# A change to a kernel

A Trainium2 kernel in raw Bass. Each change is traced through the code before it is run; then its result is given, and at the end why.

## The inputs

From the reference program:

~~~python
D_MODEL = 1024
BATCH = 1
SEQ = 512
DEPTH = 2
N_MIXERS = 4
HEAD_DIM = 64
N_HEADS = D_MODEL // HEAD_DIM
SWA_KV_HEADS = 4
SWA_WINDOW = 128
SWA_BLOCK = 128
NSA_KV_GROUPS = 2
NSA_CMP_LEN = 32
NSA_CMP_STRIDE = 16
NSA_SEL_LEN = 64
NSA_TOPK = 8
NSA_WINDOW = 512
NSA_QBLOCK = 64
NSA_FORCE_BONUS = 1.0e4
GLA_HEADS = 4
GLA_DK = D_MODEL // 2
GLA_DV = D_MODEL
GLA_GATE_RANK = 16
GLA_TAU = 16.0
GLA_CHUNK = 64
POOL_WINDOWS = (2, 4, 8, 16)
POOL_GROUP = D_MODEL // 4
MEM_LEN = 256
XATTN_HEADS = 4
FFN_DIM = 2816
DN_ALPHA = (2 * DEPTH) ** 0.25
DN_BETA = (8 * DEPTH) ** -0.25
LN_EPS = 1e-5
NEG_INF = -1e30
SWA_IN = N_HEADS * HEAD_DIM + 2 * SWA_KV_HEADS * HEAD_DIM
NSA_IN = N_HEADS * HEAD_DIM + 6 * NSA_KV_GROUPS * HEAD_DIM + 3 * N_HEADS
GLA_IN = 2 * GLA_DK + 2 * GLA_DV + GLA_GATE_RANK
kernel_name = 'hybrid_interleaved_deepnorm_macaron_block'
~~~

The reference program's inputs, by name, type and shape:

~~~text
x: float32 [1, 512, 1024]
mem: float32 [1, 256, 1024]
ln_g: float32 [2, 4, 1024]
ln_b: float32 [2, 4, 1024]
ffn1_w_gate: float32 [2, 1024, 2816]
ffn1_w_up: float32 [2, 1024, 2816]
ffn1_w_down: float32 [2, 2816, 1024]
ffn2_w_gate: float32 [2, 1024, 2816]
ffn2_w_up: float32 [2, 1024, 2816]
ffn2_w_down: float32 [2, 2816, 1024]
xattn_w_q: float32 [2, 1024, 1024]
xattn_w_kv: float32 [2, 1024, 2048]
xattn_w_o: float32 [2, 1024, 1024]
swa_w_in: float32 [1, 1024, 1536]
swa_sinks: float32 [1, 16]
swa_w_out: float32 [1, 1024, 1024]
nsa_w_in: float32 [1, 1024, 1840]
nsa_cmp_pos: float32 [1, 2, 32, 64]
nsa_cmp_w1: float32 [1, 2, 32, 64, 64]
nsa_cmp_w2: float32 [1, 2, 64, 64]
nsa_w_out: float32 [1, 1024, 1024]
gla_w_in: float32 [0, 1024, 3088]
gla_w_gate2: float32 [0, 16, 512]
gla_b_gate: float32 [0, 512]
gla_norm_g: float32 [0, 256]
gla_w_out: float32 [0, 1024, 1024]
pool_w: float32 [0, 4, 256, 256]
pool_scale: float32 [0, 1024]
~~~

## The kernel

This version passes the check below. Parts that the changes do not touch are left out, as marked.

~~~python
from contextlib import ExitStack
import numpy as np
import concourse.bass as bass
from concourse import mybir
ALU = mybir.AluOpType
ACT = mybir.ActivationFunctionType
AX = mybir.AxisListType
F32 = mybir.dt.float32
F32R = mybir.dt.float32r
I32 = mybir.dt.int32
P = 128
D = 1024
KC = D // P
SEQ = 512
NT = SEQ // P
MEM = 256
MT = MEM // P
DEPTH = 2
HEADS = 16
FFN = 2816
FPARTS = (8, 7, 7)
NCMP = SEQ // 16 - 1
CL = 32
EPS = 1e-5
ALPHA = (2 * DEPTH) ** 0.25
MASKED = -1.0e34
SLOTS = 4
SLAB = KC * P
NLN = 4 * DEPTH
MEM_FILL = {0: (0, 0, 8), 1: (0, 8, 8), 2: (1, 0, 4), 3: (1, 4, 4), 4: (1, 8, 4), 5: (1, 12, 4)}
FILL_BANKS = (2, 3, 6, 7)
assert sum(FPARTS) * P == FFN
class Stage:
    def __init__(self, kind, s0, n, x=None, part=None, nf=None, h0=None, w=None, ln=None, first=None, last=None,
                 of=None):
        self.kind, self.s0, self.n, self.x, self.part, self.nf, self.h0 = kind, s0, n, x, part, nf, h0
        self.w, self.ln, self.first, self.last, self.of = w, ln, first, last, of
        self.id = self.sem = None
class Unit:
    def __init__(self, u, b, half, head, br, i, keys, g, first, last):
        self.u, self.b, self.half, self.head, self.br = u, b, half, head, br
        self.i, self.keys, self.g, self.first, self.last = i, keys, g, first, last
class Group:
    def __init__(self, g, br, b, half, head, first):
        self.g, self.br, self.b, self.half, self.head, self.first = g, br, b, half, head, first
        self.last = first
class Block:
    def __init__(self, b, first):
        self.b, self.first, self.last, self.groups = b, first, first, 0
class Turn:
    def __init__(self, kind):
        self.kind, self.units, self.groups, self.blocks = kind, [], [], []
        self.heads = self.n = self.ng = self.nb = 0
def kv_slabs(kind):
    if kind == "swa":
        return [("v", 0), ("v", 1), ("k", 0), ("k", 1)]
    return [("k", 2), ("k", 3), ("v", 0), ("v", 1), ("g", 2), ("k", 0), ("k", 1)]
def head_pairs(kind):
    if kind == "swa":
        return [(i, i + 4) if e == 0 else (8 + i, 12 + i) for i in range(4) for e in range(2)]
    return [(c, c + 8) for c in range(8)]
def plan():
    stages, chunks = [], []
    def stage(kind, sizes, **more):
        stages.append(Stage(kind, len(chunks), len(sizes), **more))
        chunks.extend(sizes)
    def memory(ln):
        if ln in MEM_FILL:
            layer, c0, n = MEM_FILL[ln]
            stage("mem", [KC] * n, h0=c0, w=(layer, 0), ln=ln)
    ln = 0
    def ffn(layer, which, ln):
        for part, nf in enumerate(FPARTS):
            h0 = sum(FPARTS[:part])
            stage("up", [KC] * (2 * nf), x=ln, part=part, nf=nf, h0=h0, w=(layer, which))
            stage("out", [nf] * KC, part=part, nf=nf, h0=h0, ln=ln, w=(layer, which),
                  first=part == 0, last=part == len(FPARTS) - 1, of="ffn")
        memory(ln)
# ... lines 79 to 81 left out
        kind = "swa" if layer == 0 else "nsa"
# ... lines 83 to 87 left out
        stage("att_x", [KC] * KC, x=ln, w=(layer, 0))
        stage("out", [KC] * KC, part=0, nf=KC, ln=ln, first=True, last=True, of="x", w=(layer, 0))
        memory(ln)
        ln += 1
        ffn(layer, 2, ln)
        ln += 1
    return stages, chunks
def attention_units(kind):
    T = Turn(kind)
    nblocks = 2 if kind == "x" else 4
    for b in range(nblocks):
        block = Block(b, len(T.units))
        for half in ((0,) if kind == "x" else (0, 1)):
            head = b if kind == "x" else 2 * b + half
            for br in (("cmp", "sel", "win") if kind == "nsa" else (kind,)):
                if br == "cmp":
                    tiles = [(0, None)]
                elif br in ("sel", "win"):
                    tiles = [(i, list(range(i + 1))) for i in range(NT)]
                elif br == "swa":
                    tiles = [(i, [k for k in (i - 1, i) if k >= 0]) for i in range(NT)]
                else:
                    tiles = [(i, list(range(MT))) for i in range(NT)]
                for n, (i, keys) in enumerate(tiles):
                    if n == 0 or kind == "x":
                        T.groups.append(Group(g=len(T.groups), br=br, b=b, half=half, head=head,
                                                        first=len(T.units)))
                    g = T.groups[-1]
                    g.last = len(T.units)
                    T.units.append(Unit(u=len(T.units), b=b, half=half, head=head, br=br, i=i,
                                                   keys=keys, g=g.g, first=n == 0, last=n == len(tiles) - 1))
        block.last = len(T.units) - 1
        block.groups = len(T.groups)
        T.blocks.append(block)
    T.heads = nblocks if kind == "x" else 2 * nblocks
    T.n, T.ng, T.nb = len(T.units), len(T.groups), nblocks
    return T
def build(nc, io):
    stages, chunks = plan()
    total = len(chunks)
    with ExitStack() as ctx:
        def sb(name, shape, dt=F32):
            return ctx.enter_context(nc.sbuf_tensor(name, shape, dt))
        def sem(name):
            return ctx.enter_context(nc.semaphore(name))
# ... lines 133 to 135 left out
        h_hi = sb("h_hi", [P, 12, SEQ], F32R)
        h_lo = sb("h_lo", [P, 12, SEQ], F32R)
# ... lines 138 to 178 left out
        ident = sb("ident", [P, P])
# ... lines 180 to 194 left out
        sums = small[:, 80:112]
        bank = [ctx.enter_context(nc.psum_tensor(f"bank{i}", [P, 512], F32)) for i in range(8)]
        B_OT, B_PV, B_S, B_T, B_MU, B_VAR = 1, 2, 4, 6, 4, 5
        B_OUT = 6
        raw_landed = [sem(f"raw_landed{i}") for i in range(SLOTS)]
        hi_ready = sem("hi_ready")
        lo_ready = sem("lo_ready")
        slab_done = sem("slab_done")
        x_ready = [sem(f"x_ready{n}") for n in range(NLN)]
        x_in = sem("x_in")
        cleared = sem("cleared")
        x_hi0 = sem("x_hi0")
        consts_in = sem("consts_in")
        pool_set = sem("pool_set")
        iota_done = sem("iota_done")
        dist_f = sem("dist_f")
        dist_ready = sem("dist_ready")
        mem_in = sem("mem_in")
        mem_rounded = sem("mem_rounded")
# ... lines 214 to 221 left out
        for n, st in enumerate(stages):
# ... lines 223 to 241 left out
        def fill_banks(st, values):
            return sum(m.n // 2 for m in stages[:st.id] if m.kind == "mem" and (m.h0 >= KC) == values)
        def memory_out(pe, st):
            if fill_banks(st, False):
                pe.wait_ge(mem_k_evac, fill_banks(st, False))
            if fill_banks(st, True):
                pe.wait_ge(mem_v_evac, fill_banks(st, True))
        def prior(st, kind=None):
            return next(s for s in reversed(stages[:st.id]) if kind is None or s.kind == kind)
        block = ctx.enter_context(nc.Block())
        def raw_count(base, i):
            return 16 * (base // SLOTS + 1) + 16 * i
        @block.sync
        def _(sp):
            def load(base, i, src):
                if base >= SLOTS:
                    sp.wait_ge(lo_ready, base - SLOTS + 1 + SLOTS * i)
                slot = base % SLOTS
                sp.dma_start(w_raw[slot][:, 0:src.shape[-1]], src).then_inc(raw_landed[slot], 16)
# ... lines 261 to 278 left out
            for j in range(KC):
                sp.wait_ge(ln["xf"], KC * final.ln + j + 1)
                sp.dma_start(io["out"][:, j, :], x[:, j, :]).then_inc(out_done, 16)
            sp.wait_ge(out_done, 16 * KC)
        @block.gpsimd
        def _(pool):
            pool.memset(ident[:], 0.0).then_inc(pool_set, 1)
            pool.memset(ones[:], 1.0 / D).then_inc(pool_set, 1)
            pool.memset(eps[:], EPS).then_inc(pool_set, 1)
# ... lines 288 to 303 left out
            pool.affine_select(out=cd, in_=cd, compare_op=ALU.is_ge, fill=MASKED, base=-31,
                               pattern=[[128, NT], [-16, 32]], channel_multiplier=1).then_inc(dist_ready, 1)
            pool.affine_select(out=dist[:, 640:896], in_=dist[:, 640:896], compare_op=ALU.is_ge, fill=MASKED,
                               base=128, pattern=[[-1, 256]], channel_multiplier=1).then_inc(dist_ready, 1)
# ... lines 308 to 310 left out
            def split(base, i, n):
                slot = base % SLOTS
                pool.wait_ge(hi_ready, base + 1 + SLOTS * i)
                pool.tensor_tensor(w_lo[slot][:, 0:n * P], w_raw[slot][:, 0:n * P],
                                   w_hi[slot][:, 0:n * P].bitcast(F32), ALU.subtract).then_inc(lo_ready, 1)
            s = 0
            while s < total:
# ... lines 318 to 328 left out
        def _(act):
            def round_slab(base, i=0):
                if base >= total:
                    return
                slot = base % SLOTS
                act.wait_ge(raw_landed[slot], raw_count(base, i))
                if base >= SLOTS:
                    act.wait_ge(slab_done, base - SLOTS + 1 + SLOTS * i)
                act.activation(w_hi[slot][:], w_raw[slot][:], ACT.Copy).then_inc(hi_ready, 1)
            act.dma_start(x[:], io["x"]).then_inc(x_in, 16)
            act.dma_start(lng[:], io["ln_g"]).then_inc(consts_in, 16)
            act.dma_start(lnb[:], io["ln_b"]).then_inc(consts_in, 16)
            act.dma_start(sinks[:], io["sinks"]).then_inc(consts_in, 16)
            act.dma_start(mem_raw, io["mem"]).then_inc(mem_in, 16)
            act.wait_ge(x_in, 16)
            for k in range(KC):
                act.activation(x_hi[:, k, :], x[:, k, :], ACT.Copy).then_inc(x_hi0, 1)
            for s in range(SLOTS - 1):
                round_slab(s)
            def up(st):
                z = st.sem
                def gate(base, i, p, q):
                    round_slab(base + 3, i)
                    act.wait_ge(slab_done, base + 1 + SLOTS * i)
                    if st.part or q >= 2:
                        act.wait_ge(z["hidden"], st.h0 + p - 1)
                    act.activation(gated[q % 2], bank[2 * (q % 2)][:], ACT.Silu).then_inc(z["gated"], 1)
                    round_slab(base + 4, i)
                def hi(p, q):
                    act.wait_ge(z["hidden"], st.h0 + p + 1)
                    act.activation(h_hi[:, bass.ds(p, 1), :].rearrange("p a t -> p (a t)"), hidden[q % 2],
                                   ACT.Copy).then_inc(z["hhi"], 1)
                lead = 2 - st.nf % 2
                for p in range(lead):
                    gate(st.s0 + 2 * p, 0, p, p)
                    if p:
                        hi(p - 1, p - 1)
                with act.Fori(0, (st.nf - lead) // 2) as i:
                    for k in range(2):
                        q = lead + k
                        gate(st.s0 + 2 * q, i, q + 2 * i, q)
                        hi(q - 1 + 2 * i, q - 1)
                hi(st.nf - 1, st.nf - 1)
            def out(st):
                if st is final:
                    for k in range(3, KC):
                        round_slab(st.s0 + k)
                else:
                    with act.Fori(0, 2) as i:
                        for k in range(4):
                            round_slab(st.s0 + k + 3, i)
                if st.last:
                    norm(st)
            def norm(st):
                c0 = KC * st.ln
                fill = MEM_FILL[st.ln][2] if st.ln in MEM_FILL else 0
                f0 = st.s0 + st.n
                if fill:
                    round_slab(f0 + 3)
                for j in range(KC):
                    act.wait_ge(ln["dev"], c0 + j + 1)
                    if j >= 4:
                        act.wait_ge(ln["var"], c0 + j - 3)
                    act.activation(square[j % 4], x[:, j, :], ACT.Square).then_inc(ln["sq"], 1)
                act.wait_ge(ln["var"], c0 + KC)
                act.activation(std, bank[B_VAR][:], ACT.Sqrt, bias=eps[:, 0:1]).then_inc(ln["std"], 1)
                for j in range(KC):
                    if j % 2 == 0 and 4 + j // 2 < min(fill + 3, 8):
                        round_slab(f0 + 4 + j // 2)
                    act.wait_ge(ln["norm"], c0 + j + 1)
                    b = lnb[:, st.ln, j:j + 1]
                    if st is not final:
                        act.activation(x_hi[:, j, :], x[:, j, :], ACT.Identity, bias=b)
                    act.activation(x[:, j, :], x[:, j, :], ACT.Identity, bias=b).then_inc(ln["xf"], 1)
            def memory(st):
                for k in range(1, st.n):
                    if k >= 4 and k + 4 < st.n + 3:
                        round_slab(st.s0 + k + 4)
                    if k % 2 == 0:
                        continue
                    act.wait_ge(slab_done, st.s0 + k + 1)
                    c = st.h0 + k - 1
                    if c < KC:
                        act.activation(memkT[:, c:c + 2, :].rearrange("p c m -> p (c m)"), bank[FILL_BANKS[k // 2]][:],
                                       ACT.Copy).then_inc(mem_k_evac, 1)
                    else:
                        act.activation(feat[k // 2], bank[FILL_BANKS[k // 2]][:],
                                       ACT.Copy).then_inc(mem_v_feat, 1)
            def kv(st):
                z = st.sem
                if st.kind == "kv_nsa":
                    act.wait_ge(x_ready[st.x], KC)
                    act.wait_ge(mem_v_tr, fill_banks(st, True))
                    for half in range(2):
                        r = slice(64 * half, 64 * half + 64)
                        act.dma_start(cw1[r], io["cmp_w1"]).then_inc(cmp_in, 16)
                        act.dma_start(cw2[r], io["cmp_w2"]).then_inc(cmp_in, 16)
                        act.dma_start(cpos[r], io["cmp_pos"]).then_inc(cmp_in, 16)
                for n, (what, m) in enumerate(kv_slabs(st.kind[3:])):
                    round_slab(st.s0 + n + 3)
                    act.wait_ge(slab_done, st.s0 + n + 1)
                    dst = keysT[:, m, :] if what == "k" else (feat if st.kind == "kv_swa" else feat_nsa)[m]
                    act.activation(dst, bank[n % 4][:], ACT.Copy).then_inc(z["aevac"], 1)
                if st.kind == "kv_nsa":
                    act.wait_ge(z["tr"], 3)
# ... lines 434 to 438 left out
                    act.wait_ge(z["c2"], 1)
                    act.activation(kcmpT, bank[6][:, 0:NCMP], ACT.Copy).then_inc(z["c2e"], 1)
                    act.wait_ge(z["c2"], 2)
                    for half in range(2):
                        act.activation(vcmp[:, 64 * half:64 * half + 64], bank[7 - 4 * half][0:NCMP, 0:64],
                                       ACT.Copy).then_inc(z["c2e"], 1)
            def attention(st):
                z = st.sem
                kind = st.kind[4:]
                T = attention_units(kind)
# ... lines 449 to 452 left out
                def q_evac(b, i):
                    for n in range(nslab):
                        c = nslab * b.b + n
                        round_slab(st.s0 + c + 3, i)
                        act.wait_ge(slab_done, st.s0 + c + 1 + SLOTS * i)
                        act.activation(qs[b.b % 2][:, n, :], bank[0][:], ACT.Copy,
                                       scale=1 / 16 if kind == "x" else 0.125).then_inc(z["q"], 1)
                def bias(h, i):
                    if h >= 2:
                        last = max(u.u for u in T.units if u.head == h - 2)
                        act.wait_ge(z["add"], last + 1 + T.n * i)
                    act.activation(biasb[h % 2][:, 0:span.stop - span.start], dist[:, span], ACT.Copy,
                                   scale=slopes[:, bass.ds(h + T.heads * i, 1)]).then_inc(z["bias"], 1)
                def softmax_exp(u, i):
                    act.wait_ge(z["nm"], u.u + 1 + T.n * i)
# ... lines 468 to 483 left out
                def sink(g, i):
                    h = T.groups[g].head
                    act.activation(sinkexp[:, 4 * (g % 4):4 * (g % 4) + 4], negm[:, 4 * (g % 4):4 * (g % 4) + 4],
                                   ACT.Exp, bias=sinks[:, bass.ds(h + T.heads * i, 1)]).then_inc(z["sink"], 1)
                def probT_evac(u, i):
                    act.wait_ge(z["t"], u.u + 1 + T.n * i)
                    if u.u >= 2:
                        act.wait_ge(z["pv"], u.u - 1 + T.n * i)
                    if u.br == "cmp":
                        act.activation(probT[u.u % 2][0:NCMP, :], bank[B_T + u.u % 2][0:NCMP, :],
                                       ACT.Copy).then_inc(z["pt"], 1)
                    else:
                        w = P * len(u.keys)
                        act.activation(probT[u.u % 2][:, 0:w], bank[B_T + u.u % 2][:, 0:w], ACT.Copy).then_inc(z["pt"], 1)
                def out_hi(b, i):
                    for n in range(nslab):
                        c = nslab * b.b + n
                        act.wait_ge(z["ot"], c + 1 + SLOTS * i)
                        act.activation(h_hi[:, bass.ds(c + SLOTS * i, 1), :].rearrange("p a t -> p (a t)"),
                                       bank[B_OT][:], ACT.Copy).then_inc(z["ohi"], 1)
                if kind != "x":
                    act.wait_ge(dist_ready, 4)
                with act.Fori(0, SLOTS * 2 // (T.nb * nslab)) as i:
                    for t in range(T.n + 9):
                        for b in T.blocks:
                            if t == max(b.first - 1 - nslab, 0):
                                q_evac(b, i)
                        if kind != "x":
                            for h in range(T.heads):
                                first = min(u.u for u in T.units if u.head == h)
                                if t == max(first - 2, 0):
                                    bias(h, i)
                        if 2 <= t <= T.n + 1:
                            probT_evac(T.units[t - 2], i)
                        if t < T.n:
                            softmax_exp(T.units[t], i)
                            if kind == "swa" and T.units[t].last:
                                sink(T.units[t].g, i)
                        for b in T.blocks:
                            if t == b.last + 7:
                                out_hi(b, i)
            for st in stages:
                if st.kind == "up":
                    up(st)
                elif st.kind == "out":
                    out(st)
                elif st.kind == "mem":
                    memory(st)
                elif st.kind.startswith("kv"):
                    kv(st)
                else:
                    attention(st)
                if st.id == 0:
                    act.wait_ge(mem_in, 16)
                    act.activation(mem_hi, mem_raw, ACT.Copy).then_inc(mem_rounded, 1)
        @block.vector
        def _(dve):
            dve.wait_ge(iota_done, 3)
            dve.tensor_copy(dist[:, 0:512], dist_i[:, 0:512]).then_inc(dist_f, 1)
            dve.tensor_scalar(dist[:, 512:640], dist_i[:, 512:640], 15.5, None, ALU.add).then_inc(dist_f, 1)
            dve.tensor_copy(dist[:, 640:896], dist_i[:, 640:896]).then_inc(dist_f, 1)
            dve.wait_ge(consts_in, 48)
            dve.wait_ge(x_in, 16)
            for k in range(KC):
                dve.wait_ge(x_hi0, k + 1)
                dve.tensor_tensor(x_lo[:, k, :], x[:, k, :], x_hi[:, k, :].bitcast(F32),
                                  ALU.subtract).then_inc(x_ready[0], 1)
            def up(st):
                z = st.sem
                if st.part == 0:
                    dve.sem_inc(stages[st.id + 1].sem["free"], 2)
                def hid(base, i, p, q):
                    dve.wait_ge(z["gated"], st.h0 + p + 1)
                    dve.wait_ge(slab_done, base + 2 + SLOTS * i)
                    if st.part or q >= 2:
                        dve.wait_ge(z["hhi"], st.h0 + p - 1)
                        dve.wait_ge(z["hlo"], st.h0 + p - 1)
                    dve.scalar_tensor_tensor(out=hidden[q % 2], in0=gated[q % 2], scalar=0.5,
                                             in1=bank[2 * (q % 2) + 1][:], op0=ALU.mult,
                                             op1=ALU.mult).then_inc(z["hidden"], 1)
                def lo(p, q):
                    dve.wait_ge(z["hhi"], st.h0 + p + 1)
                    dve.tensor_tensor(h_lo[:, bass.ds(p, 1), :].rearrange("p a t -> p (a t)"), hidden[q % 2],
                                      h_hi[:, bass.ds(p, 1), :].rearrange("p a t -> p (a t)").bitcast(F32),
                                      ALU.subtract).then_inc(z["hlo"], 1)
                lead = 2 - st.nf % 2
                for p in range(lead):
                    hid(st.s0 + 2 * p, 0, p, p)
                    if p:
                        lo(p - 1, p - 1)
                with dve.Fori(0, (st.nf - lead) // 2) as i:
                    for k in range(2):
                        q = lead + k
                        hid(st.s0 + 2 * q, i, q + 2 * i, q)
                        lo(q - 1 + 2 * i, q - 1)
                lo(st.nf - 1, st.nf - 1)
            def out(st):
# ... lines 581 to 585 left out
                with dve.Fori(0, 2) as i:
                    for k in range(4):
                        j = k + 4 * i
                        xj = x[:, bass.ds(j, 1), :].rearrange("p a t -> p (a t)")
                        dve.wait_ge(slab_done, st.s0 + k + 1 + SLOTS * i)
                        if st.first:
                            dve.scalar_tensor_tensor(out=xj, in0=xj, scalar=ALPHA, in1=bank[B_OUT + k % 2][:],
# ... lines 593 to 601 left out
            def norm(st):
                c0 = KC * st.ln
                dve.wait_ge(ln["mu"], st.ln + 1)
                for j in range(KC):
                    dve.tensor_tensor(x[:, j, :], x[:, j, :], bank[B_MU][:], ALU.subtract).then_inc(ln["dev"], 1)
                dve.wait_ge(ln["std"], st.ln + 1)
                dve.reciprocal(rstd, std).then_inc(ln["rstd"], 1)
                dve.wait_ge(ln["rstd"], st.ln + 1)
                dve.wait_ge(ln["sq"], c0 + KC)
                if st.ln == 0:
                    dve.wait_ge(consts_in, 48)
                def lo(j):
                    dve.wait_ge(ln["xf"], c0 + j + 1)
                    dve.tensor_tensor(x_lo[:, j, :], x[:, j, :], x_hi[:, j, :].bitcast(F32),
                                      ALU.subtract).then_inc(x_ready[st.ln + 1], 1)
                for j in range(KC):
                    dve.scalar_tensor_tensor(out=x[:, j, :], in0=x[:, j, :], scalar=lng[:, st.ln, j:j + 1],
# ... lines 619 to 624 left out
            def memory(st):
                if st.h0 < KC:
                    return
                for m in range(st.n // 2):
                    c = (st.h0 - KC + 2 * m) * P
                    dve.wait_ge(mem_v_tr, fill_banks(st, True) + m + 1)
                    dve.tensor_copy(memv[:, :, c:c + 2 * P].rearrange("p i (s d) -> p i s d", s=2),
                                    bank[FILL_BANKS[m]][:].rearrange("p (s i d) -> p i s d", s=2, i=MT)
                                    ).then_inc(mem_v_evac, 1)
            def kv(st):
                z = st.sem
                def values():
                    for n in range(2):
                        dve.wait_ge(z["tr"], n + 1)
                        dve.tensor_copy(vals[:, n, :, :].rearrange("p i d -> p (i d)"),
                                        bank[6 + n][:]).then_inc(z["devac"], 1)
# ... lines 641 to 655 left out
            def attention(st):
                z = st.sem
                kind = st.kind[4:]
                T = attention_units(kind)
# ... lines 660 to 665 left out
                def link(ins, i):
                    links[0] += 1
                    ins.then_inc(z["chain"], 1)
                    dve.wait_ge(z["chain"], links[0] + per_turn * i)
                def add(u, i):
# ... lines 671 to 685 left out
                    if u.br == "cmp":
                        def blocks(t):
                            return t.rearrange("p (i n) -> p i n", i=NT)[:, :, 0:NCMP]
# ... lines 689 to 693 left out
                        dve.tensor_tensor(s3, s3, m[:, :, None].to_broadcast([P, NT, NCMP]),
                                          ALU.subtract).then_inc(z["nm"], 1)
                        dve.sem_inc(z["add"], 1)
                        return
# ... lines 698 to 710 left out
                def cmp_sum(u, i):
                    dve.wait_ge(z["p"], u.u + 1 + T.n * i)
                    slot = 4 * (u.g % 8)
                    p3 = prob[u.u % 3][:, 0:P].rearrange("p (i n) -> p i n", i=NT)
                    dve.tensor_reduce(sums[:, slot:slot + 4], p3[:, :, 0:NCMP], AX.X, ALU.add).then_inc(z["csum"], 1)
                def finish(g, i):
                    slot = 4 * (g.g % 8)
                    src = bank[B_PV + g.g % 2]
                    dve.wait_ge(z["p"], g.last + 1 + T.n * i)
                    if kind == "x":
                        u = T.units[g.first]
                        r = rinv[:, g.g % 2:g.g % 2 + 1]
                        if g.g >= 2:
                            dve.wait_ge(z["fin"], g.g - 1 + T.ng * i)
                        link(dve.reciprocal(r, sums[:, slot:slot + 1]), i)
                        dve.wait_ge(z["pv"], u.u + 1 + T.n * i)
                        if u.first and g.b >= 2:
                            dve.wait_ge(z["ot"], 2 * (g.b - 1) + SLOTS * i)
                        dst = otok[g.b % 2].rearrange("p (i d) -> p i d", i=NT)[:, u.i, :]
                        dve.tensor_scalar(dst, src[:, 0:256], r, None, ALU.mult).then_inc(z["fin"], 1)
                        return
                    dst = otok[g.b % 2][:, 0:512].rearrange("p (i h d) -> p i h d", i=NT, h=2)[:, :, g.half, :]
                    s3 = src[:, 0:256].rearrange("p (i d) -> p i d", i=NT)
                    if kind == "swa":
                        dve.wait_ge(z["sink"], g.g + 1 + T.ng * i)
                        link(dve.tensor_tensor(tot, sums[:, slot:slot + 4], sinkexp[:, 4 * (g.g % 4):4 * (g.g % 4) + 4], ALU.add), i)
                        link(dve.reciprocal(rinv, tot), i)
                        r = rinv
                    else:
                        br = ("cmp", "sel", "win").index(g.br)
                        if br == 0:
                            n = sum(v.br == "cmp" for v in T.groups[:g.g + 1])
                            dve.wait_ge(z["csum"], n + 8 * i)
                            link(dve.tensor_scalar(tot, sums[:, slot:slot + 4], 1.0e-30, None, ALU.max), i)
                            link(dve.reciprocal(rinv, tot), i)
                        else:
                            link(dve.reciprocal(rinv, sums[:, slot:slot + 4]), i)
                        col = bass.ds(16 * br + g.head + T.heads * i, 1)
                        gt = gates[:, :, col].rearrange("p i a -> p (i a)")
                        link(dve.tensor_tensor(rgate, rinv, gt, ALU.mult), i)
                        r = rgate
                    dve.wait_ge(z["pv"], g.last + 1 + T.n * i)
                    if g.b >= 2 and g.first == T.blocks[g.b].first:
                        dve.wait_ge(z["ot"], g.b - 1 + SLOTS * i)
                    rb = r[:, :, None].to_broadcast([P, NT, 64])
                    if g.br in ("swa", "cmp"):
                        dve.tensor_tensor(dst, s3, rb, ALU.mult).then_inc(z["fin"], 1)
                    else:
                        t3 = otmp.rearrange("p (i d) -> p i d", i=NT)
                        link(dve.tensor_tensor(t3, s3, rb, ALU.mult), i)
                        dve.wait_ge(z["fin"], g.g + T.ng * i)
                        dve.tensor_tensor(dst, dst, t3, ALU.add).then_inc(z["fin"], 1)
                def out_lo(b, i):
                    for n in range(nslab):
                        c = nslab * b.b + n
                        dve.wait_ge(z["ohi"], c + 1 + SLOTS * i)
                        at = bass.ds(c + SLOTS * i, 1)
                        dve.tensor_tensor(h_lo[:, at, :].rearrange("p a t -> p (a t)"), bank[B_OT][:],
                                          h_hi[:, at, :].rearrange("p a t -> p (a t)").bitcast(F32),
                                          ALU.subtract).then_inc(z["olo"], 1)
                with dve.Fori(0, SLOTS * 2 // (T.nb * nslab)) as i:
                    for t in range(T.n + 9):
                        if t < T.n:
                            add(T.units[t], i)
                        if 1 <= t <= T.n and T.units[t - 1].br == "cmp":
                            cmp_sum(T.units[t - 1], i)
                        for g in T.groups:
                            if t == g.last + 4:
                                finish(g, i)
                        for b in T.blocks:
                            if t == b.last + 7:
                                out_lo(b, i)
                    assert links[0] == per_turn, (links, per_turn)
            for st in stages:
                if st.kind == "up":
                    up(st)
                elif st.kind == "out":
                    out(st)
                elif st.kind == "mem":
                    memory(st)
                elif st.kind.startswith("kv"):
# ... lines 792 to 794 left out
                if st.id == 1:
                    dve.wait_ge(mem_rounded, 1)
                    dve.tensor_tensor(mem_lo, mem_raw, mem_hi.bitcast(F32), ALU.subtract).then_inc(mem_split, 1)
        @block.tensor
        def _(pe):
            def slab_ready(base, i):
                pe.wait_ge(hi_ready, base + 1 + SLOTS * i)
                pe.wait_ge(lo_ready, base + 1 + SLOTS * i)
            def product(base, dst, m_hi, m_lo, n, chunk_wait=None):
                slot = base % SLOTS
                for k in range(n):
                    if chunk_wait is not None:
                        pe.wait_ge(chunk_wait[0], chunk_wait[1] + k + 1)
                    w = slice(k * P, (k + 1) * P)
                    pe.matmul(dst, w_hi[slot][:, w], m_hi[:, k, :], start=k == 0, stop=False)
                    pe.matmul(dst, w_hi[slot][:, w], m_lo[:, k, :], start=False, stop=False)
                    last = pe.matmul(dst, w_lo[slot][:, w], m_hi[:, k, :], start=False, stop=k == n - 1)
                last.then_inc(slab_done, 1)
            def up(st):
                z = st.sem
                def pair(base, i, p, q):
                    if q == 1 and st.part == 0:
                        memory_out(pe, st)
                    for n, used in enumerate((z["gated"], z["hidden"])):
                        slab_ready(base + n, i)
                        if st.part or q >= 2:
                            pe.wait_ge(used, st.h0 + p - 1)
                        product(base + n, bank[2 * (q % 2) + n][:], x_hi, x_lo, KC,
                                (x_ready[st.x], 0) if q == 0 and n == 0 and st.part == 0 else None)
                lead = 2 - st.nf % 2
                for p in range(lead):
                    pair(st.s0 + 2 * p, 0, p, p)
                with pe.Fori(0, (st.nf - lead) // 2) as i:
                    for k in range(2):
                        pair(st.s0 + 2 * (lead + k), i, lead + k + 2 * i, lead + k)
# ... lines 830 to 850 left out
            def transpose_bank(dst, src):
                for k in range(4):
                    block = slice(k * P, (k + 1) * P)
                    last = pe.transpose(dst[:, block], src[:, block], ident[:])
                return last
            def memory_slabs(st, start, stop):
                if st.ln == 0 and start == 0:
                    pe.wait_ge(mem_split, 1)
                for n in range(start, stop):
                    slab_ready(st.s0 + n, 0)
                    product(st.s0 + n, bank[FILL_BANKS[n // 2]][:, MEM * (n % 2):MEM * (n % 2 + 1)], mem_hi, mem_lo, KC)
                    if st.h0 >= KC and n >= 5 and n % 2 == 1:
                        memory_values(st, (n - 5) // 2)
            def memory_values(st, m):
                pe.wait_ge(mem_v_feat, fill_banks(st, True) + m + 1)
                transpose_bank(bank[FILL_BANKS[m]], feat[m]).then_inc(mem_v_tr, 1)
            def memory(st):
                memory_slabs(st, 2 if st.n == KC else 0, st.n)
                if st.h0 >= KC:
                    for m in range(st.n // 2 - 2, st.n // 2):
                        memory_values(st, m)
# ... lines 872 to 875 left out
                def turn(n):
                    pe.wait_ge(z["aevac"], n + 1)
                    src = (feat if st.kind == "kv_swa" else feat_nsa)[what[n][1]]
                    transpose_bank(bank[(6, 7, 3)[turned.index(n)]], src).then_inc(z["tr"], 1)
# ... lines 880 to 909 left out
            def attention(st):
                z = st.sem
                kind = st.kind[4:]
                T = attention_units(kind)
                nslab = 2 if kind == "x" else 1
                qs, otok = (qs_mem, otok_mem) if kind == "x" else (qs_mix, otok_mix)
                def q_block(b, i):
                    for n in range(nslab):
                        c = nslab * b.b + n
                        slab_ready(st.s0 + c, i)
                        if c:
                            pe.wait_ge(z["q"], c + SLOTS * i)
                        product(st.s0 + c, bank[0][:], x_hi, x_lo, KC,
                                (x_ready[st.x], 0) if kind == "x" and c == 0 else None)
                def scores(u, i):
                    if kind == "x" and u.u == 0:
                        memory_out(pe, st)
                    if u.u == T.blocks[u.b].first:
                        pe.wait_ge(z["q"], nslab * (u.b + 1) + SLOTS * i)
                    if u.u >= 2:
                        pe.wait_ge(z["p"] if kind == "x" else z["add"], u.u - 1 + T.n * i)
# ... lines 931 to 947 left out
                def transposes(u, i):
                    pe.wait_ge(z["p"], u.u + 1 + T.n * i)
                    if u.u >= 2:
                        pe.wait_ge(z["pt"], u.u - 1 + T.n * i)
                    dst, src = bank[B_T + u.u % 2], prob[u.u % 3]
                    if u.br == "cmp":
                        for n in range(NT):
                            last = pe.transpose(dst[0:NCMP, n * P:(n + 1) * P], src[:, 32 * n:32 * n + NCMP], ident[:])
                    else:
                        for n in range(len(u.keys)):
                            last = pe.transpose(dst[:, n * P:(n + 1) * P], src[:, n * P:(n + 1) * P], ident[:])
                    last.then_inc(z["t"], 1)
                def values(u, i):
                    pe.wait_ge(z["pt"], u.u + 1 + T.n * i)
                    if u.first or kind == "x":
                        if u.g >= 2:
                            pe.wait_ge(z["fin"], u.g - 1 + T.ng * i)
                    dst, src = bank[B_PV + u.g % 2], probT[u.u % 2]
                    c = slice(64 * u.half, 64 * u.half + 64)
                    if u.br == "cmp":
                        for n in range(NT):
                            last = pe.matmul(dst[:, 64 * n:64 * n + 64], src[0:NCMP, n * P:(n + 1) * P], vcmp[:, c],
                                             start=True, stop=True)
                    elif kind == "x":
                        for n in range(MT):
                            last = pe.matmul(dst[:, 0:256], src[:, n * P:(n + 1) * P],
                                             memv[:, n, bass.ds(256 * u.b + 512 * i, 256)], start=n == 0, stop=n == MT - 1)
                    else:
                        v = {"sel": 0, "win": 1, "swa": u.b % 2}[u.br]
                        for n, key in enumerate(u.keys):
                            last = pe.matmul(dst[:, 64 * u.i:64 * u.i + 64], src[:, n * P:(n + 1) * P],
                                             vals[:, v, key, c], start=n == 0, stop=n == len(u.keys) - 1)
                    last.then_inc(z["pv"], 1)
                def out_transpose(b, i):
                    pe.wait_ge(z["fin"], b.groups + T.ng * i)
                    for n in range(nslab):
                        c = nslab * b.b + n
                        if c:
                            pe.wait_ge(z["olo"], c + SLOTS * i)
                        for k in range(NT):
                            width = 256 if kind == "x" else P
                            last = pe.transpose(bank[B_OT][:, k * P:(k + 1) * P],
                                                otok[b.b % 2][:, width * k + n * P:width * k + (n + 1) * P], ident[:])
                        last.then_inc(z["ot"], 1)
                before = prior(st)
                if kind != "x":
                    pe.wait_ge(before.sem["aevac"], before.n)
                    pe.wait_ge(before.sem["devac"], 2)
                if kind == "nsa":
                    pe.wait_ge(before.sem["c2e"], 3)
                    pe.wait_ge(before.sem["gate"], 1)
                with pe.Fori(0, SLOTS * 2 // (T.nb * nslab)) as i:
                    for t in range(T.n + 9):
                        for b in T.blocks:
                            if t == max(b.first - 3, 0):
                                q_block(b, i)
                        if t < T.n:
                            scores(T.units[t], i)
                        if 2 <= t <= T.n + 1:
                            transposes(T.units[t - 2], i)
                        if 3 <= t <= T.n + 2:
                            values(T.units[t - 3], i)
                        for b in T.blocks:
                            if t == b.last + 6:
                                out_transpose(b, i)
            for st in stages:
                if st.kind == "up":
                    up(st)
                elif st.kind == "out":
                    out(st)
                elif st.kind == "mem":
                    memory(st)
                elif st.kind.startswith("kv"):
                    kv(st)
                else:
                    attention(st)
def slabs(w):
    k, n = w.shape
    return w.reshape(k // P, P, n // P, P).transpose(2, 1, 0, 3).reshape(n // P, P, k)
# ... lines 1027 to 1029 left out
    def memory(ln):
        if ln in MEM_FILL:
            layer, c0, n = MEM_FILL[ln]
            w8.append(mem_slabs[layer][c0:c0 + n])
    def ffn(i, gate, up, down):
        g, u = slabs(a[gate][i]), slabs(a[up][i])
        at = 0
        for nf in FPARTS:
            w8.append(np.stack([g[at:at + nf], u[at:at + nf]], 1).reshape(2 * nf, P, D))
            d = slabs(a[down][i][at * P:(at + nf) * P])
            (w8 if nf == 8 else w7).append(d)
            at += nf
# ... lines 1042 to 1044 left out
        kind = "swa" if i == 0 else "nsa"
# ... lines 1046 to 1064 left out
    def feature_major(t, n):
        return np.ascontiguousarray(t.reshape(n, KC, P).transpose(2, 1, 0))
# ... lines 1067 to 1079 left out
def kernel(**inputs):
    import concourse.bacc as bacc
    from concourse.bass_utils import run_bass_kernel_spmd
    arrays = {k: np.ascontiguousarray(v) for k, v in lay_out({k: np.asarray(v) for k, v in inputs.items()}).items()}
    nc = bacc.Bacc("TRN2", target_bir_lowering=False, num_devices=1)
    io = {k: nc.dram_tensor(k + "_dram", v.shape, mybir.dt.from_np(v.dtype), kind="ExternalInput").ap()
          for k, v in arrays.items()}
    io["out"] = nc.dram_tensor("out_dram", (P, KC, SEQ), F32, kind="ExternalOutput").ap()
    build(nc, io)
    r = run_bass_kernel_spmd(nc, [{k + "_dram": v for k, v in arrays.items()}], core_ids=[0])
    return r.results[0]["out_dram"].transpose(2, 1, 0).reshape(1, SEQ, D)
~~~

## The check

Each version is built for the chip and then run in the instruction-level simulator with its race detector on. The run must end, and the outputs must be finite and agree with the reference within bounds. A version can fail by a data race, a semaphore race, a deadlock, NaN or inf, wrong values, a read of memory that it has not written, or a refusal by the build. The simulator fills memory that was never written with NaN and refuses most reads of bytes that still belong to an earlier tile. The race detector takes semaphore waits and drains, with what follows from them, as order. Queue order serves between TensorE's matmuls and transposes, except in the row-tile case below; on another engine it does not order a compute instruction's write after an earlier compute instruction's read, whatever the distance. It also counts as data races, when nothing orders them, two engines on one PSUM bank and 32-partition quadrant, reads included; two matmuls from different row tiles of one tiling mode into one bank and quadrant; and two Pool instructions in which different Q7 cores both read or both write the same 16 partitions, the cores being counted from each operand's start partition. A wait on an engine's compute instruction covers its earlier compute instructions. Most reads of SBUF or PSUM bytes last written under another tensor's name are refused, padding included.

## Change 1, to the kernel above

~~~diff
--- before.py
+++ after.py
@@ -94,7 +94,7 @@
     return stages, chunks
 def attention_units(kind):
     T = Turn(kind)
-    nblocks = 2 if kind == "x" else 4
+    nblocks = 4
     for b in range(nblocks):
         block = Block(b, len(T.units))
         for half in ((0,) if kind == "x" else (0, 1)):
@@ -201,7 +201,7 @@
         lo_ready = sem("lo_ready")
         slab_done = sem("slab_done")
         x_ready = [sem(f"x_ready{n}") for n in range(NLN)]
-        x_in = sem("x_in")
+        x_in = [sem(f"x_in{i}") for i in range(4)]
         cleared = sem("cleared")
         x_hi0 = sem("x_hi0")
         consts_in = sem("consts_in")
@@ -335,15 +335,17 @@
                 if base >= SLOTS:
                     act.wait_ge(slab_done, base - SLOTS + 1 + SLOTS * i)
                 act.activation(w_hi[slot][:], w_raw[slot][:], ACT.Copy).then_inc(hi_ready, 1)
-            act.dma_start(x[:], io["x"]).then_inc(x_in, 16)
+            for n in range(4):
+                act.dma_start(x[:, 2 * n:2 * n + 2, :], io["x"][:, 2 * n:2 * n + 2, :]).then_inc(x_in[n], 16)
             act.dma_start(lng[:], io["ln_g"]).then_inc(consts_in, 16)
             act.dma_start(lnb[:], io["ln_b"]).then_inc(consts_in, 16)
             act.dma_start(sinks[:], io["sinks"]).then_inc(consts_in, 16)
             act.dma_start(mem_raw, io["mem"]).then_inc(mem_in, 16)
-            act.wait_ge(x_in, 16)
+            round_slab(0)
             for k in range(KC):
+                act.wait_ge(x_in[k // 2], 16)
                 act.activation(x_hi[:, k, :], x[:, k, :], ACT.Copy).then_inc(x_hi0, 1)
-            for s in range(SLOTS - 1):
+            for s in range(1, SLOTS - 1):
                 round_slab(s)
             def up(st):
                 z = st.sem
@@ -383,18 +385,26 @@
                 c0 = KC * st.ln
                 fill = MEM_FILL[st.ln][2] if st.ln in MEM_FILL else 0
                 f0 = st.s0 + st.n
+                ahead = 3
                 if fill:
                     round_slab(f0 + 3)
+                    ahead = 4
+                if fill == KC:
+                    round_slab(f0 + 4)
+                    ahead = 5
                 for j in range(KC):
                     act.wait_ge(ln["dev"], c0 + j + 1)
                     if j >= 4:
                         act.wait_ge(ln["var"], c0 + j - 3)
                     act.activation(square[j % 4], x[:, j, :], ACT.Square).then_inc(ln["sq"], 1)
+                if fill == KC:
+                    round_slab(f0 + 5)
+                    ahead = 6
                 act.wait_ge(ln["var"], c0 + KC)
                 act.activation(std, bank[B_VAR][:], ACT.Sqrt, bias=eps[:, 0:1]).then_inc(ln["std"], 1)
                 for j in range(KC):
-                    if j % 2 == 0 and 4 + j // 2 < min(fill + 3, 8):
-                        round_slab(f0 + 4 + j // 2)
+                    if fill and j % 2 == 0 and ahead + j // 2 < fill + 3:
+                        round_slab(f0 + ahead + j // 2)
                     act.wait_ge(ln["norm"], c0 + j + 1)
                     b = lnb[:, st.ln, j:j + 1]
                     if st is not final:
@@ -402,8 +412,8 @@
                     act.activation(x[:, j, :], x[:, j, :], ACT.Identity, bias=b).then_inc(ln["xf"], 1)
             def memory(st):
                 for k in range(1, st.n):
-                    if k >= 4 and k + 4 < st.n + 3:
-                        round_slab(st.s0 + k + 4)
+                    if st.n == KC and k == 6:
+                        round_slab(st.s0 + st.n + 2)
                     if k % 2 == 0:
                         continue
                     act.wait_ge(slab_done, st.s0 + k + 1)
@@ -542,9 +552,8 @@
             dve.tensor_copy(dist[:, 0:512], dist_i[:, 0:512]).then_inc(dist_f, 1)
             dve.tensor_scalar(dist[:, 512:640], dist_i[:, 512:640], 15.5, None, ALU.add).then_inc(dist_f, 1)
             dve.tensor_copy(dist[:, 640:896], dist_i[:, 640:896]).then_inc(dist_f, 1)
-            dve.wait_ge(consts_in, 48)
-            dve.wait_ge(x_in, 16)
             for k in range(KC):
+                dve.wait_ge(x_in[k // 2], 16)
                 dve.wait_ge(x_hi0, k + 1)
                 dve.tensor_tensor(x_lo[:, k, :], x[:, k, :], x_hi[:, k, :].bitcast(F32),
                                   ALU.subtract).then_inc(x_ready[0], 1)
~~~

### Trace

1. Hunks in order.
 - `nblocks = 4` for every kind: changes the block, unit, group and trip counts of kind "x", and through them every `z[...]` count of the cross-attention stage.
 - `x_in` becomes four semaphores.
 - ACT loads `x` in four DMAs of two chunks each, calls `round_slab(0)` before the x_hi copies, and the remaining initial rounds start at 1.
 - `norm` on ACT: with fill == KC slabs f0+4 to f0+9 are rounded at new points, with a new `ahead` offset.
 - `memory` on ACT: one round at k == 6 replaces the rounds at k >= 4.
 - DVE prologue: `consts_in` and the single `x_in` wait go; per-chunk `x_in[k // 2]` waits come in.

2. x loads. `x[:, 2 * n:2 * n + 2, :]` covers chunks 0-1, 2-3, 4-5, 6-7, each DMA with its own semaphore reaching 16. ACT at k = 0 waits x_in[0], at k = 7 x_in[3]; DVE does the same before it reads x. Each semaphore has one increment source, so 16 means that its own piece has landed, as the Trainium skill's DMA page states for a full count. Closed.

3. Does the lost `consts_in` wait leave lng or lnb unguarded? DVE in `norm` has `if st.ln == 0: dve.wait_ge(consts_in, 48)` ahead of the first use of lng. ACT reads lnb after `act.wait_ge(ln["norm"], c0 + j + 1)`, a count that DVE raises behind that wait; sinks is read in a later stage. Closed by those lines.

4. Initial rounds: `round_slab(0)`, then 1 and 2. The order 0, 1, 2 is kept, so hi_ready counts still name slabs. raw_landed[0] at 16 needs only SP's load, and base < SLOTS needs no slab_done. Closed.

5. Norm rounds, fill = 8: f0+3, f0+4, f0+5, then j = 0, 2, 4, 6 give f0+6 to f0+9, since 9 < 11; `memory` at k == 6 gives s0+10. Each of f0+3 to f0+10 appears once, in order. Fill = 4: f0+3, then j = 0, 2, 4 give f0+4 to f0+6, and j = 6 fails 7 < 7. No gap. Fill = 0: nothing is added.

6. Can the earlier rounds block? f0+4 waits slab_done f0+1, which is memory slab 0. PE's `memory` starts at 2 when n == KC, so slabs 0 and 1 run in PE's norm, whose lines are left out; their place against the mean and variance matmuls is not known. f0+9 waits slab_done f0+6, slabs 0 to 5; PE issues product 5 before `memory_values(st, 0)`, so no feature is needed yet. At k == 6, s0+10 needs slab 6, which on a values fill follows `memory_values(st, 0)`; its feat 0 was written by ACT at k = 1. Nothing printed blocks here.

7. Cross attention counts. Before: 2 blocks, T.n = 8, trips 8 // (2*2) = 2. After: 4 blocks of 4 units, T.n = 16, T.ng = 16, trips 8 // (4*2) = 1. Blocks have first 0, 4, 8, 12 and last 3, 7, 11, 15; c = 2b + n runs 0 to 7. The memv columns `256 * u.b + 512 * i` run from 0 to 768. The loop runs t to 24, and the last out_hi falls at t = 22. Indices fit.

8. Buffer reuse: qs[b % 2] for block 2 is written by ACT at t = 5, after softmax_exp(4) waited for nm 5; nm 5 rests on the scores of unit 4, later on PE than units 0 to 3. otok for block 2 waits `ot` >= 2*(2-1) = 2, both transposes of block 0. Those hold. Rounds: q_evac c rounds s0+c+3, and PE's q_block(2) needs s0+4 and s0+5, rounded at c = 1 and c = 2. Holds.

9. Does the order of the out path still work now that units remain after the first block's end? PE handles block 0 at t = 3 + 6 = 9: `out_transpose(b, i)`. For c = 0 it waits `fin` >= 4, which DVE meets at t = 7 with finish(3), then raises ot to 1. For c = 1 it runs `pe.wait_ge(z["olo"], c + SLOTS * i)`, that is olo >= 1.

10. Who raises olo to 1? DVE `out_lo` at t = b.last + 7 = 10, after `dve.wait_ge(z["ohi"], c + 1 + SLOTS * i)`, ohi >= 1. Who raises ohi to 1? ACT `out_hi` at t = 10, the last item of ACT's iteration.

11. Ahead of that, ACT at t = 10 meets `if 2 <= t <= T.n + 1`, now 2 <= 10 <= 17, and runs `probT_evac(T.units[8], i)`, whose first line is `act.wait_ge(z["t"], u.u + 1 + T.n * i)`, t >= 9. The ninth increment of z["t"] comes from PE `transposes(T.units[8])`, which PE issues at its t = 10. PE is still at t = 9, held at olo >= 1. So PE waits for DVE, DVE for ACT, and ACT for PE.

12. Could another instruction supply one of the counts? z["t"] has one increment per unit in `transposes`; through PE's t = 9 units 0 to 7 are done, count 8. The second iteration variable is gone (one trip). olo and ohi rise only in out_lo and out_hi. ACT's queue is in order, so out_hi cannot pass the waiting probT_evac. A second leg agrees: ACT's softmax_exp(10) needs nm 11, hence scores(10), also at PE's t = 10; the lines in `add` that show the score wait are left out, but step 11 does not need them.

13. Why did this hold before? With T.n = 8 the bound was t <= 9, so ACT at t = 10 had no probT_evac and no softmax_exp for block 1's end-of-trip work beyond it; out_hi(0) ran freely. For swa and nsa nslab is 1: block 0's out_transpose has only c = 0, `if c:` skips the olo wait, and block 1's wait on olo >= 1 comes a block later. The new cycle is peculiar to x, with two slabs per block and further units behind them.

14. Weighing. The x-load split, the removed waits and the moved rounds close on the printed lines; the place of PE's slabs 0 and 1 in norm stays unseen. The cycle of steps 9 to 11 stands on printed waits alone, does not depend on timing, and is reached in the first cross-attention stage. The expected outcome is a deadlock there, with PE at olo >= 1, DVE short of ohi >= 1 and ACT at t >= 9.

Verdict before the run: it deadlocks (chance of passing: 3 in 100).

### Result

The version deadlocked.

~~~text
DeadlockException: Deadlock detected!
simulate(): machine quiescent with 22 timeline(s) still parked — deadlock:
  Core 0: PE waits for DVE, DVE waits for PE.
  The program has branches, so an instruction said to be still to come may never run.
  Core 0: PE is stuck at I-11975 (Matmult, kernel.py:998): olo_11 (Sem180) is 0 and must be >= 1. DVE I-6100 (TensorTensor, kernel.py:777) would add 1, but comes 7 instructions after I-6089, where DVE is stuck; 7 more instructions would add to it.
  Core 0: DVE is stuck at I-6089 (EventSemaphore, just before kernel.py:686): s_11 (Sem169) is 10 and must be >= 11. PE I-11722 (Matmult, kernel.py:949) adds 1 on each pass of its loop, and PE is stuck in that loop at I-11975; 15
~~~

## Trying a fix

Steps 9 to 12 found it: PE lacks olo 1 at line 998. DVE's s wait, 10 against 11, needs scores of unit 10, the leg step 12 names. The second slab must move one iteration later, behind those scores, with its consumers; four blocks stay.

~~~diff
--- before.py
+++ after.py
@@ -506,10 +506,9 @@
                         w = P * len(u.keys)
                         act.activation(probT[u.u % 2][:, 0:w], bank[B_T + u.u % 2][:, 0:w], ACT.Copy).then_inc(z["pt"], 1)
-                def out_hi(b, i):
-                    for n in range(nslab):
-                        c = nslab * b.b + n
-                        act.wait_ge(z["ot"], c + 1 + SLOTS * i)
-                        act.activation(h_hi[:, bass.ds(c + SLOTS * i, 1), :].rearrange("p a t -> p (a t)"),
-                                       bank[B_OT][:], ACT.Copy).then_inc(z["ohi"], 1)
+                def out_hi(b, n, i):
+                    c = nslab * b.b + n
+                    act.wait_ge(z["ot"], c + 1 + SLOTS * i)
+                    act.activation(h_hi[:, bass.ds(c + SLOTS * i, 1), :].rearrange("p a t -> p (a t)"),
+                                   bank[B_OT][:], ACT.Copy).then_inc(z["ohi"], 1)
                 if kind != "x":
                     act.wait_ge(dist_ready, 4)
@@ -531,6 +530,7 @@
                                 sink(T.units[t].g, i)
                         for b in T.blocks:
-                            if t == b.last + 7:
-                                out_hi(b, i)
+                            for n in range(nslab):
+                                if t == b.last + 7 + n:
+                                    out_hi(b, n, i)
             for st in stages:
                 if st.kind == "up":
@@ -770,12 +770,11 @@
                         dve.wait_ge(z["fin"], g.g + T.ng * i)
                         dve.tensor_tensor(dst, dst, t3, ALU.add).then_inc(z["fin"], 1)
-                def out_lo(b, i):
-                    for n in range(nslab):
-                        c = nslab * b.b + n
-                        dve.wait_ge(z["ohi"], c + 1 + SLOTS * i)
-                        at = bass.ds(c + SLOTS * i, 1)
-                        dve.tensor_tensor(h_lo[:, at, :].rearrange("p a t -> p (a t)"), bank[B_OT][:],
-                                          h_hi[:, at, :].rearrange("p a t -> p (a t)").bitcast(F32),
-                                          ALU.subtract).then_inc(z["olo"], 1)
+                def out_lo(b, n, i):
+                    c = nslab * b.b + n
+                    dve.wait_ge(z["ohi"], c + 1 + SLOTS * i)
+                    at = bass.ds(c + SLOTS * i, 1)
+                    dve.tensor_tensor(h_lo[:, at, :].rearrange("p a t -> p (a t)"), bank[B_OT][:],
+                                      h_hi[:, at, :].rearrange("p a t -> p (a t)").bitcast(F32),
+                                      ALU.subtract).then_inc(z["olo"], 1)
                 with dve.Fori(0, SLOTS * 2 // (T.nb * nslab)) as i:
                     for t in range(T.n + 9):
@@ -788,6 +787,7 @@
                                 finish(g, i)
                         for b in T.blocks:
-                            if t == b.last + 7:
-                                out_lo(b, i)
+                            for n in range(nslab):
+                                if t == b.last + 7 + n:
+                                    out_lo(b, n, i)
                     assert links[0] == per_turn, (links, per_turn)
             for st in stages:
@@ -988,15 +988,14 @@
                                              vals[:, v, key, c], start=n == 0, stop=n == len(u.keys) - 1)
                     last.then_inc(z["pv"], 1)
-                def out_transpose(b, i):
+                def out_transpose(b, n, i):
                     pe.wait_ge(z["fin"], b.groups + T.ng * i)
-                    for n in range(nslab):
-                        c = nslab * b.b + n
-                        if c:
-                            pe.wait_ge(z["olo"], c + SLOTS * i)
-                        for k in range(NT):
-                            width = 256 if kind == "x" else P
-                            last = pe.transpose(bank[B_OT][:, k * P:(k + 1) * P],
-                                                otok[b.b % 2][:, width * k + n * P:width * k + (n + 1) * P], ident[:])
-                        last.then_inc(z["ot"], 1)
+                    c = nslab * b.b + n
+                    if c:
+                        pe.wait_ge(z["olo"], c + SLOTS * i)
+                    for k in range(NT):
+                        width = 256 if kind == "x" else P
+                        last = pe.transpose(bank[B_OT][:, k * P:(k + 1) * P],
+                                            otok[b.b % 2][:, width * k + n * P:width * k + (n + 1) * P], ident[:])
+                    last.then_inc(z["ot"], 1)
                 before = prior(st)
                 if kind != "x":
@@ -1018,6 +1017,7 @@
                             values(T.units[t - 3], i)
                         for b in T.blocks:
-                            if t == b.last + 6:
-                                out_transpose(b, i)
+                            for n in range(nslab):
+                                if t == b.last + 6 + n:
+                                    out_transpose(b, n, i)
             for st in stages:
                 if st.kind == "up":
~~~

At t = 10 PE issues scores and transposes first, so ACT and DVE reach out_hi and out_lo for slab 0 before PE needs olo 1. Slab 1 follows at t = 11 there, ahead of finish(8) at t = 12, which needs ot 2. The last pair falls at t = 23, inside the range ending at 24. Counts are unchanged, and swa and nsa keep their schedule. A fault in left-out lines, or one hidden later, remains the risk. Chance of passing: 86 in 100.

The patched version passed the check.

The pass confirms that the cycle is gone with four blocks, the split load of `x` and the moved rounds all kept; the patched version was not run on a chip. The patch cures the fault. Slab 1's transposes now wait behind one more trip's scores, and the repeated fin wait adds nothing. Calling `out_hi` ahead of `probT_evac` and `out_lo` ahead of `add` would be another place to mend (not run), so the second slab did not have to move. No run tested a hunk alone.

## Why change 1 failed

The rule is from the code: semaphore waits and in-order engine streams. A wait must not need an increment that stands, in another engine's stream, behind a wait for work that the first engine issues only after its own wait. An increment on the other engine's next trip is harmless in itself: with two blocks PE's wait for olo 1 at t = 9 was also met by DVE at t = 10. With two blocks T.n was 8, so at t = 10 `add` and `probT_evac` were skipped and `out_lo` was free. A chip would hang as well (not run); the Trainium skill's page on debugging hangs names unsatisfiable semaphore waits as a cause.

The trace in hindsight. The trace's verdict was right. Steps 9 and 10 decided it, with step 11's account of PE held at t = 9 and the units of t = 10 behind it.

Step 11's "DVE for ACT" and step 14's "DVE short of ohi >= 1" misplace DVE. It stops earlier in that trip, at its s wait, and so waits for PE directly. ACT's stop at `probT_evac` follows from the code but is not in the message's cycle. Step 12 came near it through `scores(10)` but set the left-out lines of `add` aside.

Step 6 left the place of memory slabs 0 and 1 in PE's norm open. The patched version passes with those rounds as the change has them, which settles that doubt for the check.

To carry over. When a change adds blocks to a software-pipelined loop, take each wait in a block's epilogue that needs another engine's later trip, and check whether that engine now has loop work ahead of the increment that depends on something the waiting engine issues only after that wait.
